# A change to a kernel

A Trainium2 kernel in Tile. Each change is traced through the code before it is run; then its result is given, and at the end why.

## The inputs

From the reference program:

~~~python
D_MODEL = 1024
BATCH = 1
SEQ = 512
DEPTH = 2
GRID_W = 64
CTX_LEN = 256
EPS = 1e-6
ROPE_BASE = 10000.0
ATTN_BLOCK = 128
A_HEADS = 4
A_DK = 128
A_DV = 128
A_WIDTH = A_HEADS * A_DK
HGRN_CHUNK = 16
B_HEADS = 4
B_HALF = 64
B_DV = 2 * B_HALF
B_WIDTH = B_HEADS * B_DV
EVEN_IN = 5 * A_WIDTH + 3 * B_WIDTH
C_HEADS = 16
C_KV_HEADS = 4
C_HEAD_DIM = 64
C_WINDOW = 128
ODD_IN = (C_HEADS + 2 * C_KV_HEADS) * C_HEAD_DIM
N_EXPERTS = 16
N_GROUPS = 4
EXPERTS_PER_GROUP = N_EXPERTS // N_GROUPS
TOP_K = 2
D_EXPERT = 1024
MOE_BLOCK = 128
N_EVEN = (DEPTH + 1) // 2
N_ODD = DEPTH // 2
kernel_name = 'hybrid_hgrn2_diffattn_swa_groupmoe_dit'
F32 = jnp.float32
_drawn_inputs = setup_inputs
def setup_inputs(seed: int = 0) -> dict:
    key = jax.random.key(seed)
    ks = jax.random.split(key, 24)
    d = D_MODEL
    nrm = jax.random.normal
    return {
        'x': nrm(ks[0], (BATCH, SEQ, d), F32),
        'c': nrm(ks[1], (BATCH, d), F32),
        'ctx': nrm(ks[2], (BATCH, CTX_LEN, d), F32),
        'c_ctx': nrm(ks[3], (d,), F32),
        'ada_w': nrm(ks[4], (DEPTH, d, 6 * d), F32) * (0.5 * d ** -0.5),
        'ada_b': nrm(ks[5], (DEPTH, 6 * d), F32) * 0.02,
        'norm_mix_g': 1.0 + 0.02 * nrm(ks[6], (DEPTH, d), F32),
        'norm_ffn_g': 1.0 + 0.02 * nrm(ks[7], (DEPTH, d), F32),
        'even_w_in': nrm(ks[8], (N_EVEN, d, EVEN_IN), F32) * d ** -0.5,
        'even_w_out': nrm(ks[9], (N_EVEN, A_WIDTH + B_WIDTH, d), F32) * (A_WIDTH + B_WIDTH) ** -0.5,
        'hgrn_lb_logits': 0.1 * nrm(ks[10], (DEPTH + 1, 2, A_WIDTH), F32),
        'hgrn_onorm_g': 1.0 + 0.02 * nrm(ks[11], (N_EVEN, A_DV), F32),
        'diff_lambda': 0.1 * nrm(ks[12], (N_EVEN, 4, B_HALF), F32),
        'diff_subln_g': 1.0 + 0.02 * nrm(ks[13], (N_EVEN, B_DV), F32),
        'odd_w_qkv': nrm(ks[14], (N_ODD, d, ODD_IN), F32) * d ** -0.5,
        'odd_w_out': nrm(ks[15], (N_ODD, C_HEADS * C_HEAD_DIM, d), F32) * (C_HEADS * C_HEAD_DIM) ** -0.5,
        'swa_sink': 0.5 * nrm(ks[16], (N_ODD, C_HEADS), F32),
        'router_w': nrm(ks[17], (d, N_EXPERTS), F32) * d ** -0.5,
        'router_b': 0.01 * nrm(ks[18], (N_EXPERTS,), F32),
        'moe_w_gate': nrm(ks[19], (DEPTH, N_EXPERTS, d, D_EXPERT), F32) * d ** -0.5,
        'moe_w_up': nrm(ks[20], (DEPTH, N_EXPERTS, d, D_EXPERT), F32) * d ** -0.5,
        'moe_w_down': nrm(ks[21], (DEPTH, N_EXPERTS, D_EXPERT, d), F32) * D_EXPERT ** -0.5,
        'final_norm_g': 1.0 + 0.02 * nrm(ks[22], (d,), F32),
    }
def setup_inputs(seed=0):
    import zlib
    import numpy as np
    out = dict(_drawn_inputs(seed))
    spreads = {}
    factors = {'norm_mix_g': 2.731,
     'hgrn_lb_logits': 8.0,
     'hgrn_onorm_g': 3.161,
     'diff_subln_g': 3.577,
     'swa_sink': 64.0,
     'final_norm_g': 8.117}
    for name, (base, spread) in spreads.items():
        noise = np.random.default_rng([zlib.crc32(name.encode()), seed]).standard_normal(out[name].shape)
        drawn = base * np.exp(spread * noise) if base else spread * noise
        out[name] = __import__('jax').numpy.asarray(drawn.astype(out[name].dtype))
    for name, factor in factors.items():
        out[name] = (out[name] * factor).astype(out[name].dtype)
    return out
~~~

## The kernel

This version passes the check below. Parts that the changes do not touch are left out, as marked.

~~~python
from contextlib import ExitStack, nullcontext
import numpy as np
import concourse.bass as bass
import concourse.tile as tile
from concourse import mybir
from concourse.bass import ds
FT = mybir.dt.float32
FR = mybir.dt.float32r
BF = mybir.dt.bfloat16
I32 = mybir.dt.int32
U8 = mybir.dt.uint8
AF = mybir.ActivationFunctionType
OP = mybir.AluOpType
# ... lines 14 to 16 left out
D = 1024
SEQ = 512
CTX = 256
NT = 6
NL = 4
EPS = 1e-6
NE = 16
# ... lines 24 to 32 stand in the diff
        ranks = sorted(range(1, 16), key=lambda s: (-sum(sizes[s]), s))
        self.order = [15] + [ranks.index(s) for s in range(1, 16)]
# ... lines 35 to 43 stand in the diff
    Plan([(128,)] * 3 + [(64,), (128,)] * 6 + [(64,)]),
]
def const_arrays():
    c = {}
# ... lines 48 to 86 left out
def body(tc, a):
    nc = tc.nc
    V, S, G, T = nc.vector, nc.scalar, nc.gpsimd, nc.tensor
    off = const_arrays()[2]
    def row_bc(ap, n, offset=0):
        return bass.AP(tensor=ap.tensor, offset=ap.offset + offset, ap=[[0, 128], [1, n]])
    with ExitStack() as top:
        cp = top.enter_context(tc.tile_pool(name="const", bufs=1))
        dp = top.enter_context(tc.tile_pool(name="dram", bufs=1, space=DRAM))
        rawp = top.enter_context(tc.tile_pool(name="raw", bufs=4))
        wp = top.enter_context(tc.tile_pool(name="wp", bufs=4))
        wx = top.enter_context(tc.tile_pool(name="wx", bufs=1))
# ... lines 99 to 107 left out
        zero = cp.tile([128, 8], FT, name="zero")
        V.memset(zero, 0.0)
        nbs = [x.nb for x in PLANS]
        YD = dp.tile([(max(nbs) + OVMAX) * 128, D], FT, name="YD")
# ... lines 112 to 120 left out
        def load_raw(ap, pool=None, eng=nc.sync, order=False):
            shape = list(ap.shape)
            n = int(np.prod(shape[1:]))
            raw = (pool or rawp).tile([128, 2048], FT, name="raw", tag="w" if pool is wx else "raw")
            v = raw[:, :n]
            if len(shape) < 4:
                if len(shape) == 3:
                    v = v.rearrange("p (a b) -> p a b", a=shape[1])
                i = eng.dma_start(v, ap)
                if order or eng is not nc.sync:
                    tc.keep_in_program_order(i)
            else:
                v = v.rearrange("p (a b c) -> p a b c", a=shape[1], b=shape[2])
                for i in range(shape[2]):
                    nc.sync.dma_start(v[:, :, i], ap[:, :, i])
            return v
        newest, after = [None], []
        nsplit, raw_in_wx = [0], [False]
        def split(raw):
            k, n = raw.shape[1], int(np.prod(raw.shape[2:]))
            step = min(k, 1024 // n)
            out = []
            for k0 in range(0, k, step):
                src = raw[:, k0:k0 + step]
                nsplit[0] += 1
                if nsplit[0] % 5 == 0 and not raw_in_wx[0]:
                    t = wx.tile([128, 2048], FR, name="w")
                    parts = [t[:, x:x + step * n] for x in (0, 1024)]
                else:
                    parts = [wp.tile([128, 1024], FR, name=x)[:, :step * n] for x in ("wh", "wl")]
                if len(raw.shape) == 4:
                    v = [x.rearrange("p (k a b) -> p k a b", k=step, a=raw.shape[2]) for x in parts]
                else:
                    v = [x.rearrange("p (k a) -> p k a", k=step) for x in parts]
                S.activation(v[0], src, AF.Copy)
                with tc.issue_after(after[0].ins) if after else nullcontext():
                    newest[0] = V.tensor_sub(v[1], src, v[0].bitcast(FT))
                f = [x.rearrange("p (k a) -> p k a", k=step) for x in parts]
                out += [(f[0][:, i], f[1][:, i]) for i in range(step)]
            return out
        def finish(gen):
            while True:
                try:
                    next(gen)
                except StopIteration as e:
                    return e.value
# ... lines 167 to 170 left out
        def conditioning():
            with tc.tile_pool(name="cnd", bufs=1) as p, tc.tile_pool(name="cndp", bufs=1, space=PSUM) as pp:
# ... lines 173 to 181 left out
        def ada_group(pool, acc, li, grp, burst=2, bufs=2):
# ... lines 183 to 193 left out
            raws = [load_raw(w[:, k:k + 1]) for k in range(min(burst, 4))]
            kb = 7 if li and burst == 2 else 1
            row = pool.tile([128, 512], FT, name="mrow", bufs=bufs)
            for k in range(8):
                if k % burst == 0:
                    ps = acc()
                raw = raws.pop(0)
# ... lines 201 to 207 left out
                ahead = k + min(burst, 4)
# ... lines 209 to 217 left out
            src = row if burst < 8 else ps
# ... lines 219 to 226 left out
        def mod_bc(pool, li, part, v, name, bufs=None):
# ... lines 228 to 243 left out
                pt = pp.tile([128, 512], FT, name="acc").rearrange("p (a b) -> p a b", a=4)
# ... lines 245 to 256 left out
        def ada_first(pool, acc, li, burst=2, bufs=2):
# ... lines 258 to 289 left out
        def doubled(pool, k, n, bufs=None):
# ... lines 291 to 302 left out
        def even_mixer(modT1, streams):
            w_in = a["even_w_in"][0].rearrange("(k p) n -> p k n", p=128)
            with ExitStack() as es:
                hp = es.enter_context(tc.tile_pool(name="eh", bufs=1))
                wc = es.enter_context(tc.tile_pool(name="ec", bufs=2))
# ... lines 308 to 314 left out
                    return pp.tile([128, 512], FT, name="acc")
# ... lines 316 to 592 left out
                def b_at(ex, r, k0, n):
                    at = wk.tile([128, 768], FT, name="at")
# ... lines 595 to 617 left out
                def b_out(xs, x_in, acc, wo):
                    ws = [split(load_raw(w_out[:, 4:8, 512 * c:512 * c + 512])) for c in range(2)]
                    yrs = {}
                    def load(t):
                        if t < NT:
                            yrs[t] = wo.tile([128, 512], FT, name="yr")
                            S.dma_start(yrs[t], YC[128 * t:128 * t + 128, 512:])
                            x_in(t)
# ... lines 626 to 645 left out
                with tc.tile_pool(name="eb", bufs=2, reuse_waits="tile") as wk:
                    vts, qTs, kTs, parts, ys = {}, {}, {}, {}, {}
                    last = 4 * NT
                    def proj(j):
# ... lines 650 to 662 left out
                        parts[j] = b_parts(ps, vts[h], t)
                    def turn(j):
                        h, t = divmod(j, NT)
                        if j >= last:
                            return
                        if t == 0:
                            qTs[h] = wk.tile([128, 2, 768], FR, name="qT")
                            kTs[h] = wk.tile([128, 2, 2, 768], FR, name="kT")
                        b_turn(parts.pop(j), qTs[h], kTs[h], t)
# ... lines 672 to 678 stand in the diff
                            G.dma_start(YD[128 * b:128 * b + 128, :], YD[128 * clear[0]:128 * clear[0] + 128, :])
                    proj(0)
                    for j in range(1, NT + 1):
                        proj(j)
                        turn(j - 1)
                    gen = a_proj(0, None, wk, True)
                    def ada_early():
                        for grp in (1, 2):
                            yield from ada_group(wk, acc, 0, grp, bufs=1)
                        modT1.append((yield from ada_first(wk, acc, 1, bufs=1)))
                    ada = ada_early()
                    nxt = b_scores(qTs[0], kTs[0], 0)
                    for j in range(last):
                        h, t = divmod(j, NT)
                        if t == 0:
                            ys[h] = wc.tile([128, NT, 128], FT, name="ya", bufs=1)
                        at = b_at(*nxt)
# ... lines 696 to 720 left out
                with tc.tile_pool(name="ea", bufs=2, reuse_waits="tile") as wk:
# ... lines 722 to 730 left out
                    for h in range(4):
                        cur, nxt = nxt, []
                        if h < 3:
                            y = wc.tile([128, NT, 128], FT, name="ya", bufs=1)
                            gen = a_proj(h + 1, nxt, wk)
                        else:
                            h0.release()
                            xs, x_in = streams()
                            wo = tc.alloc_tile_pool(name="wo", bufs=2, side="right")
                            y = wo.tile([128, NT, 128], FT, name="y3", bufs=1)
                            gen = b_out(xs, x_in, acc, wo)
# ... lines 742 to 797 left out
        def odd_mixer(xs, raws, combine, modT, yT_pool):
            w = a["odd_w_qkv"][0].rearrange("(k p) n -> p k n", p=128)
            with ExitStack() as es:
# ... lines 801 to 811 left out
                    ps = pp.tile([128, 512], FT, name="acc")
# ... lines 813 to 816 left out
                def load(c, eng=nc.sync):
                    return [load_raw(w[:, 4 * kh:4 * kh + 4, 512 * c:512 * c + 512], eng=eng) for kh in range(2)]
                def parts(raws):
                    return [x for raw in raws for x in split(raw)]
# ... lines 821 to 825 left out
                        pt = pp.tile([128, 512], FT, name="acc")
# ... lines 827 to 832 left out
                    pt = pp.tile([128, 512], FT, name="acc")
# ... lines 834 to 837 left out
                with tc.tile_pool(name="qpp", bufs=4, space=PSUM) as pp:
                    with tc.tile_pool(name="qc", bufs=2) as wk:
# ... lines 840 to 859 left out
                    qp_ = es.enter_context(tc.tile_pool(name="qq", bufs=1))
                    qq = qp_.tile([128, NL, 1024], FT, name="qq")
                    with tc.tile_pool(name="qr", bufs=2) as wk:
# ... lines 863 to 880 left out
                    return pp.tile([128, 512], FT, name="acc")
# ... lines 882 to 884 left out
                def scores(u, i):
                    G, t = divmod(u, NL)
                    h = 4 * G + i
                    b0, b1 = span(u)
                    nb = b1 - b0 + 1
# ... lines 890 to 939 left out
                for u in range(4 * NL):
                    G, t = divmod(u, NL)
                    b0, b1 = span(u)
                    blocks = [4, 5] + list(range(b0, b1 + 1))
# ... lines 944 to 947 left out
                    for j in range(nk + 2):
                        if j < nk:
# ... lines 950 to 952 left out
                            at = wk.tile([128, 512], FT, name="at", bufs=4)
# ... lines 954 to 960 left out
                        if j < 4 and u + 1 < 4 * NL:
                            scores(u + 1, j)
                        b = j - 2
                        if b >= 0:
                            for i in range(2):
                                T.matmul(po[64 * i:64 * i + 64], vt[:, blocks[b], 64 * G:64 * G + 64],
                                         ats[b].rearrange("p (j i q) -> p j i q", j=2, i=2)[:, :, i], start=b == 0,
                                         stop=b == nk - 1, tile_position=(0, 64 * i))
                    next(ada, None)
                    V.tensor_mul(yT[:, 2 * G:2 * G + 2, 128 * t:128 * t + 128], po, rb.rearrange("p (j q) -> p j q", j=2))
                    soft.pop(u)
                    if t in (1, 2) and G < 3:
# ... lines 973 to 984 stand in the diff
                G.indirect_dma_start(out=y, out_offset=None, in_=YD[:, :], compute_op=OP.add if c or one else OP.bypass,
                                     in_offset=bass.IndirectOffsetOnAxis(ap=ix[c][:, t:t + 1], axis=0))
            def spread(o, cols):
# ... lines 988 to 993 left out
            def gates():
                if one:
                    g2.append(keep.tile([128, D], FT, name="g210", tag="xh0"))
                    spread(g2[0], gcol[:, :8])
                    return
                for v in range(2):
                    g2.append(keep.tile([128, D], FT, name=f"g2{li}{v}", tag=("xh0", "xl0")[v]))
                    S.dma_start(g2[v], row_bc(MOD[li], D, v * 6 * D + 5 * D))
            wg, wu, wd = (a[n][li] for n in ("moe_w_gate", "moe_w_up", "moe_w_down"))
            H = dp.tile([nt * 128, D], FT, name=f"H{li}")
            sh = [128, nt, 16]
            dsi = [keep.tile([128, nt], I32, name=f"dsi{li}{c}") for c in range(2)]
            dse = [keep.tile([128, nt], I32, name=f"dse{li}{c}") for c in range(2)]
            raw_in_wx[0] = True
            with ExitStack() as es:
                kp = es.enter_context(tc.tile_pool(name=f"mk_{li}", bufs=1))
                psum = es.enter_context(tc.tile_pool(name=f"mps{li}", bufs=6, space=PSUM))
                def tp(shape):
                    return psum.tile(shape, FT, name="tp", bufs=2)
                def acc():
                    return psum.tile([128, 512], FT, name="acc")
                NBT = NB + OVMAX
                if one:
                    gcol = kp.tile([128, 16], FT, name="gcol")
                esi = kp.tile([128, 16], I32, name="esi")
                eoi = kp.tile([128, 16], I32, name="eoi")
# ... lines 1020 to 1028 stand in the diff
                    i = G.indirect_dma_start(out=xg[:rows], out_offset=None, in_=H[:, :], in_offset=bass.IndirectOffsetOnAxis(ap=ix, axis=0))
                    if not in_loop:
                        tc.keep_in_program_order(i)
# ... lines 1032 to 1041 stand in the diff
                    v = src.rearrange("p (u x j) -> p u j x", x=128, j=2)
                    for i in range(k):
                        T.transpose(pt[:, i], v[:, i // 2, i % 2], ident[:m, :m])
                    return pt
                def parts(pt, oh, ol):
                    S.activation(oh, pt, AF.Copy)
                    V.tensor_sub(ol, pt, oh.bitcast(FT))
# ... lines 1049 to 1060 stand in the diff
                        late.setdefault((step, pe), []).append(fn)
                    def do(step, pe):
                        for fn in late.pop((step, pe), []):
                            fn()
                    def gather(p, first, step):
                        b, m = p["b"], p["m"]
                        def get():
# ... lines 1068 to 1075 stand in the diff
                            p["ix"] = (rowi if m == 128 else again[m][:, 0])[:, b:b + 1]
                            p["xg"] = fetch(rowi[:m, b:b + 1], p["n"] % 2 == 0, m)
                        def turn(q):
# ... lines 1079 to 1085 stand in the diff
                        def store(q):
                            if m < 128:
                                p["x"] = wk2.tile([128, 8, m], FT, name="xn", tag="xh" if one else "xn", bufs=1)
                                halves(p["x"], p["pt"])
                            else:
                                parts(p["pt"], *(p[x][:, 4 * q:4 * q + 4] for x in ("xh", "xl")))
                        at(first, False, get)
                        for q in range(2 if m == 128 else 1):
                            at(step + q, True, lambda q=q: turn(q))
                            at(step + 1 + q, False, lambda q=q: store(q))
                    slots, n = [], 0
# ... lines 1097 to 1103 stand in the diff
                    total = 12 * len(slots)
                    ahead, raws, regs = {}, {}, {}
                    def expert(s):
# ... lines 1107 to 1109 left out
                        return e
                    def load(u, eng=nc.sync, order=False):
                        s, q = divmod(u, 12)
# ... lines 1113 to 1123 stand in the diff
                    def unit(u):
                        if u not in raws:
                            raws[u] = ahead.pop(u) if u in ahead else load(u)
                        return raws[u]
                    def weights(i):
                        s, q = divmod(i, 12)
                        m, kh, c = q // 2 % 2, q % 2, q // 4
                        if slots[s][0]["m"] < 128:
                            return [], [unit(i)]
                        if q >= 8:
                            return split(unit(i)), [unit(i)]
                        if in_loop:
                            return split(part(m, kh, c)), []
                        rs = [unit(12 * s + 4 * m + 2 * kh + x) for x in range(2)]
                        return [w for r in rs for w in split(r[:, :, 512 * c:512 * c + 512])], rs
                    def hidden(p, c, step):
                        pg, pu = p["ps"]
                        def vec():
                            if c == 0:
                                p["h"] = [wk.tile([128, 8, 128], FR, name=x, bufs=1) for x in ("hh", "hl")]
                            sg = wk.tile([128, 512], FT, name="sg", bufs=1 if one else 2)
                            S.activation(sg, pg, AF.Silu)
                            V.tensor_mul(sg, sg, pu)
                            p["sg"] = sg
                        def turn():
                            p["pt"] = turned(p["sg"])
                        at(step, False, vec)
                        at(step, True, turn)
                        at(step + 1, False, lambda: parts(p["pt"], *(x[:, 4 * c:4 * c + 4] for x in p["h"])))
                    def hidden_thin(p, step):
                        pg, pu = p["ps"]
                        m = p["m"]
                        def vec():
                            sg = wk.tile([128, 512], FT, name="sg", bufs=1 if one else 2)[:, :8 * m]
                            S.activation(sg, pg[:, :8 * m], AF.Silu)
                            V.tensor_mul(sg, sg, pu[:, :8 * m])
                            p["sg"] = sg
                        def turn():
                            p["pt"] = turned(p["sg"])
                        def store():
                            p["h"] = wk.tile([128, 8, m], FT, name="hn", tag="hh" if one else "hn", bufs=1)
                            halves(p["h"].rearrange("p (r i) t -> p i r t", r=128 // m), p["pt"].rearrange("p i (r t) -> p i r t", t=m))
                        if step is None:
                            vec()
                            turn()
# ... lines 1169 to 1180 left out
                    def pick(p, step):
                        def vec():
                            rf = p["ix"]
                            if p["m"] == 128:
                                rf = wk.tile([128, 1], FT, name="rf", bufs=1)
                                V.tensor_copy(rf, p["ix"])
                            p["P"] = wk.tile([128, 512], FT, name="P", tag="sg", bufs=1 if one else 2)
                            for t in EARLY:
                                V.tensor_scalar(p["P"][:, 128 * t:128 * t + 128], C("iota"), 128.0 * t, rf[:, 0:1], OP.add, OP.is_equal)
# ... lines 1190 to 1195 left out
                    def y_tile():
                        return wk2.tile([128, 8, 128], FT, name="y", bufs=1 if one else 2).rearrange("p a b -> p (a b)")
# ... lines 1198 to 1200 left out
                            V.scalar_tensor_tensor(y[rows, at_], po, p["sw"][rows], g2[0][rows, cs], OP.mult, OP.mult)
# ... lines 1202 to 1216 left out
                    def direct(p, step):
                        def vec():
                            p["y"] = gated(p)
                            if not one:
                                store_rows(p, weighted(p))
                        def add():
                            for t in EARLY:
                                for _, rows, at_, cs in pieces(p):
# ... lines 1225 to 1227 left out
                                    V.tensor_add(xs[t][:, cs], xs[t][:, cs], ps)
                                if one:
                                    finale(t)
                        at(step, False, vec)
                        at(step, True, add)
                    def result(p, step):
# ... lines 1234 to 1239 stand in the diff
                                if in_loop:
                                    gather(p, -lead, -lead + 3)
                                else:
# ... lines 1243 to 1249 stand in the diff
                    if not in_loop:
                        for eng, us in zip((nc.sync, G), AHEAD[li]):
                            for u in us:
                                ahead[u] = load(u, eng, True)
                    ws = weights(0)
                    for i in range(total + 2):
# ... lines 1256 to 1258 left out
                        if i < total:
# ... lines 1260 to 1263 left out
                            last = s == len(slots) - 1
# ... lines 1265 to 1270 left out
                            for p in ps_:
                                if p["m"] == 128:
                                    for k, (wh, wl) in enumerate(split_):
                                        if q < 8:
                                            kk = 4 * kh + k
                                            mm3(p["ps"][m], p["xh"][:, kk], p["xl"][:, kk], wh, wl, kk == 0, kk == 7)
# ... lines 1277 to 1281 left out
                                elif not whole or not 4 <= q < 8:
                                    for x, raw in enumerate(as_is):
                                        for j in range(2):
                                            kk = (4 * kh + 2 * x if whole and q < 8 else 2 * (q % 4)) + j
                                            o = p["ps"][(m if whole else q // 4) if q < 8 else 0]
                                            thin(o, (p["x"] if q < 8 else p["h"])[:, kk], raw[:, j], kk == 0, kk == 7)
                            for p in ps_:
                                if p["m"] == 128 and q in (3, 7):
                                    hidden(p, c, i + 1)
                                elif p["m"] < 128 and q == (3 if whole else 7):
                                    if whole:
# ... lines 1293 to 1302 stand in the diff
                with ExitStack() as rs:
                    rp = rs.enter_context(tc.tile_pool(name=f"rt{li}", bufs=1))
                    hs = rs.enter_context(ExitStack())
# ... lines 1306 to 1313 left out
                    for t in range(nt):
                        V.memset(val[:, :, t, 0], float(128 * t))
# ... lines 1316 to 1389 left out
                    for x, bufs in enumerate(ROOM[li]):
                        room.append(tc.alloc_tile_pool(name=f"mr{li}{x}", bufs=bufs, side="right", reuse_waits="tile"))
# ... lines 1392 to 1462 left out
                    ix = kp.tile([128, 1], I32, name="ix0")
# ... lines 1464 to 1474 left out
                    es_ = tt(inner(rank), outer(C(f"order{li}")), OP.is_equal, q3)
                    V.tensor_copy(esi, red(tt(es_, inner(e16), OP.mult, q3), OP.add, q2))
                    eq = tt(outer(rank), inner(e16), OP.is_equal, q3)
                    base = red(tt(eq, inner(C(f"base{li}")), OP.mult, q3), OP.add, q2)
                    alloc = red(tt(eq, inner(C(f"alloc{li}")), OP.mult, q3), OP.add, q2)
                    ov = tt(cn, alloc, OP.subtract, q2)
                    top = tt(alloc, base, OP.add, q2)
                    s6 = [128, 16, 6]
                    om = stt(e16[:, None, :6].to_broadcast(s6), 128.0, ov[:, :, None].to_broadcast(s6), OP.mult, OP.is_lt, s6)
                    ovb = red(om, OP.add, q2)
                    ovs = red(tt(inner(ovb), tt(outer(e16), inner(e16), OP.is_gt, q3), OP.mult, q3), OP.add, q2)
                    ove = tt(ovs, ovb, OP.add, q2)
                    V.tensor_copy(nov, ove[:, 15:16])
# ... lines 1488 to 1494 stand in the diff
                    de = tt(de, base[:, None, :].to_broadcast(sh), OP.add)
                    n2 = [128, 2, nt]
                    dst = tl(n2)
                    for c in range(2):
                        red(tt(ohs[c], de, OP.mult), OP.add, [128, nt], dst[:, c])
                        V.tensor_copy(dsi[c], dst[:, c])
                        V.tensor_scalar(dse[c], dst[:, c], float(ZERO), None, OP.min)
# ... lines 1502 to 1512 left out
                    gen = run([(lambda s=s: nc.sync.value_load(esi[0:1, s:s + 1], min_val=0, max_val=15)) if s else 0 for s in range(16)],
# ... lines 1514 to 1523 left out
                    row = stt(red(ge, OP.add, [128, 2 * nt]), -128.0, dv, OP.mult, OP.add, [128, 2 * nt])
# ... lines 1525 to 1527 left out
                    n4 = [128, 2 * nt, NBT, 5]
                    pv = hq.tile(n4, BF, name="pv")
                    V.tensor_tensor(pv, ohb[:, :, :, None].to_broadcast(n4),
                                    val.rearrange("p c t i -> p (c t) i")[:, :, None, :].to_broadcast(n4), OP.mult)
                    tb = tp([128, NBT, 5])
                    for i in range(2 * nt):
                        T.matmul(tb, ohr[:, i], pv[:, i], start=i == 0, stop=i == 2 * nt - 1)
                    tbs = tl([128, NBT, 2])
# ... lines 1536 to 1593 stand in the diff
                    ys[u] = wk.tile([128, D], FT, name="yg", bufs=4)
                for c in range(2):
                    for u in new:
                        fetch_y(u, c, ys[u], dsi)
                if t not in EARLY:
                    V.tensor_mul(ys[t], ys[t], g2[t // NL])
                    V.tensor_add(xs[t], xs[t], ys[t])
# ... lines 1601 to 1612 left out
        xs = [None] * NT
        def streams():
            xp = tc.alloc_tile_pool(name="xs", bufs=1, side="right")
            top.callback(xp.release)
            xcp.append(tc.alloc_tile_pool(name="xc", bufs=1, side="right"))
            for t in range(NT):
                xs[t] = (xp if t < NL else xcp[0]).tile([128, D], FT, name=f"xs{t}")
            return xs, lambda t: S.dma_start(xs[t], x_src(t))
        wo, y3, gains = even_mixer(modT1, streams)
        keep = top.enter_context(tc.tile_pool(name="keep", bufs=1))
        def tiles(t):
            return slice(128 * t, 128 * t + 128)
        def y_of(yT, yp):
            def f(wk, t, q):
                yh, yl = (x[:, 4 * q:4 * q + 4] for x in yp[t])
                if (t, q) not in done:
                    done.append((t, q))
                    src = yT[:, 4 * q:4 * q + 4, tiles(t)]
                    S.activation(yh, src, AF.Copy)
                    V.tensor_sub(yl, src, yh.bitcast(FT))
                return yh, yl
            done = []
            return f
# ... lines 1636 to 1642 stand in the diff
            dump("x2_0", NT)
            xcp[0].release()
            yTp.append(tc.alloc_tile_pool(name="yT", bufs=1, side="right"))
            yTp.append(yTp[0].tile([128, 8, 512], FT, name="yT"))
            return yTp[1]
        odd_mixer(xs, raws, combine0, modT1[0], yT_pool)
        yp = tc.alloc_tile_pool(name="yp", bufs=1, side="right")
        y_get = y_of(yTp[1], [[yp.tile([128, 8, 128], FR, name=f"{x}{t}") for x in ("yTh", "yTl")] for t in range(NL)])
        w1 = a["odd_w_out"][0].rearrange("(k p) n -> p k n", p=128)
        ffn(
            1, NL, xs, keep,
            lambda acc, wk: project_out(1, NL, lambda kh, cs: load_raw(w1[:, 4 * kh:4 * kh + 4, cs]), y_get, lambda t, cs: None, xs, acc, wk),
# ... lines 1655 to 1658 left out
def kernel(**inputs):
# ... lines 1660 to 1663 left out
    consts, masks, _ = const_arrays()
# ... lines 1665 to 1673 left out
~~~

## The check

Each version is built for the chip and then run in the instruction-level simulator with its race detector on. The run must end, and the outputs must be finite and agree with the reference within bounds. A version can fail by a data race, a semaphore race, a deadlock, NaN or inf, wrong values, a read of memory that it has not written, or a refusal by the build. The simulator fills memory that was never written with NaN and refuses most reads of bytes that still belong to an earlier tile. Tile gives a tile its slot at its first write; tiles of one tag take their slots in the order in which the code first writes them, while other ready work may be reordered; a deadlock over slots is found when the kernel is built.

## Change 1, to the kernel above

~~~diff
--- before.py
+++ after.py
@@ -24,9 +24,11 @@
 OVMAX = 12
 ROOM = [(5, 1, 3), (2, 4, 1, 3)]
 BRIEF = [True, False]
-FIRST = ["00009111333112", "009311002222444"]
+FIRST = ["000091113331100009111112", "009311002222444"]
 ROUND = ["00009111112", "009311002222444"]
 AHEAD = [(range(11), range(11, 12)), (range(12), range(0))]
+LOOP_AFTER = [[*range(12, 20)], [*range(12, 18), 19, 20]]
+LOOP_POOL = [2, 3]
 class Plan:
     def __init__(self, sizes):
         self.sizes = sizes
@@ -35,9 +37,10 @@
         self.base, self.alloc, self.blocks = np.zeros(16), np.zeros(16), []
         self.nb = 0
         for s in range(16):
-            self.base[self.order[s]] = 128 * self.nb
+            b = self.nb + (OVMAX if s == 15 else 0)
+            self.base[self.order[s]] = 128 * b
             self.alloc[self.order[s]] = sum(sizes[s])
-            self.blocks.append([self.nb + x for x in range(len(sizes[s]))])
+            self.blocks.append([b + x for x in range(len(sizes[s]))])
             self.nb += len(sizes[s])
 PLANS = [
     Plan([(128,)] * 5 + [(128, 32)] + [(128,)] * 2 + [(64,)] + [(128,)] * 2 + [(128, 32)] + [(128,)] * 3 + [(64,)]),
@@ -672,7 +675,7 @@
                     z = wk.tile([128, 768], FT, name="z", tag="at")[:, :256]
                     G.memset(z, 0.0)
                     thin = {b for x in PLANS for bs, ms in zip(x.blocks, x.sizes) for b, m in zip(bs, ms) if m < 128}
-                    clear = sorted(thin | set(range(min(nbs), max(nbs) + OVMAX)))
+                    clear = sorted(thin | set(range(min(nbs) - 1, max(nbs) + OVMAX)))
                     G.dma_start(YD[128 * clear[0]:128 * clear[0] + 128, :].rearrange("p (a b) -> p a b", a=4), z[:, None, :].to_broadcast([128, 4, 256]))
                     def clear_next(n):
                         for b in clear[1 + 2 * n:3 + 2 * n]:
@@ -973,12 +976,12 @@
                         keys(G + 1, t - 1)
                     if u + 2 < 4 * NL:
                         queries(u + 2)
-        def ffn(li, nt, xs, keep, project, after_project, before_loop):
+        def ffn(li, nt, xs, keep, project, after_project, at_end):
             plan = PLANS[li]
             NB = plan.nb
             one = nt <= NL
-            EARLY = range(nt if one else 2)
-            ZERO = (NB - 1) * 128
+            EARLY = range(NL)
+            ZERO = (NB - 1 + OVMAX) * 128
             g2 = []
             ys = {}
             def fetch_y(t, c, y, ix):
@@ -1020,9 +1023,9 @@
                 nov = kp.tile([128, 1], I32, name="nov")
                 rowi = kp.tile([128, NBT], I32, name="rowi")
                 roww = kp.tile([128, NBT], FT, name="roww")
-                tab = kp.tile([128, 2, NB], FT, name="tab")
+                tab = kp.tile([128, 2, NBT], FT, name="tab")
                 sizes = sorted({m for x in plan.sizes for m in x if m < 128})
-                again = {m: kp.tile([128, 2, NB], FT, name=f"again{m}") for m in sizes}
+                again = {m: kp.tile([128, 2, NBT], FT, name=f"again{m}") for m in sizes}
                 x0 = [keep.tile([128, 8, 128], FR, name=x + str(li), tag=x) for x in ("xh0", "xl0")]
                 def fetch(ix, other=False, rows=128):
                     xg = keep.tile([128, D], FT, name=f"xg{li}", tag="xl0") if other else kp.tile([128, D], FT, name="xg")
@@ -1032,10 +1035,8 @@
                     return xg
                 in_loop = False
                 room = [rawp]
-                def unit(ap, u, eng, order):
-                    n = len(FIRST[li])
-                    pool = 0 if in_loop else int(FIRST[li][u] if u < n else ROUND[li][(u - n) % len(ROUND[li])])
-                    return load_raw(ap, wx if pool == 9 else room[1 + one if in_loop else pool], eng, order)
+                def loop_pool():
+                    return room[LOOP_POOL[li]]
                 def turned(src):
                     m, k = src.shape[0], src.shape[1] // 128
                     pt = tp([128, k, m])
@@ -1049,12 +1050,13 @@
                 def halves(dst, src):
                     n = src.shape[1] // 2
                     S.activation(dst[:, :n], src[:, :n], AF.Copy)
-                    V.tensor_copy(dst[:, n:], src[:, n:])
+                    newest[0] = V.tensor_copy(dst[:, n:], src[:, n:])
                 def thin(ps, x, w, start, stop):
                     m = x.shape[1]
                     n = 8 * m
                     for r in range(128 // m):
                         T.matmul(ps[m * r:m * r + m, :n], x, w[:, n * r:n * r + n], start=start, stop=stop, tile_position=(0, m * r))
+                early_units = []
                 def run(experts, blocks, sizes):
                     late = {}
                     def at(step, pe, fn):
@@ -1068,8 +1070,8 @@
                             if in_loop:
                                 p["ix"] = wk.tile([128, 1], I32, name="ix")
                                 p["sw"] = wk.tile([128, 1], FT, name="sw")
-                                V.tensor_copy(p["ix"], rowi[:, ds(b + NB, 1)])
-                                V.tensor_copy(p["sw"], roww[:, ds(b + NB, 1)])
+                                V.tensor_copy(p["ix"], rowi[:, ds(b + NB - 1, 1)])
+                                V.tensor_copy(p["sw"], roww[:, ds(b + NB - 1, 1)])
                                 p["xg"] = fetch(p["ix"][:, 0:1])
                                 return
                             p["sw"] = (roww if m == 128 else again[m][:, 1])[:, b:b + 1]
@@ -1079,7 +1081,10 @@
                             if m < 128:
                                 p["pt"] = turned(p["xg"][:m])
                                 return
-                            if q == 0:
+                            if q == 0 and in_loop:
+                                p["xh"] = keep.tile([128, 8, 128], FR, name=f"xhl{li}", tag="xl0")
+                                p["xl"] = wk2.tile([128, 8, 128], FR, name="xll", tag="y", bufs=1 if one else 2)
+                            elif q == 0:
                                 for x in ("xh", "xl"):
                                     p[x] = wk2.tile([128, 8, 128], FR, name=x, bufs=1 if one else 2)
                             p["pt"] = turned(p["xg"][:, 512 * q:512 * q + 512])
@@ -1097,7 +1102,7 @@
                     for s in range(len(experts)):
                         slots.append([])
                         for b, m in zip(blocks[s], sizes[s]):
-                            r0 = (b + NB) * 128 if in_loop else b * 128
+                            r0 = (b + NB - 1) * 128 if in_loop else b * 128
                             row = (lambda i, k, r0=r0: ds(r0, 128)) if in_loop else (lambda i, k, r0=r0: slice(r0 + i, r0 + i + k))
                             slots[-1].append(dict(b=b, m=m, n=n, row=row))
                             n += 1
@@ -1113,11 +1118,11 @@
                         w = (wg, wu, wd)[q // 4][ds(expert(s), 1)].rearrange("o (u p j) n -> p (o u) (j n)", p=128, j=2)
                         k = len(FIRST[li])
                         pool = 0 if in_loop else int(FIRST[li][u] if u < k else ROUND[li][(u - k) % len(ROUND[li])])
-                        raw = load_raw(w[:, q % 4], wx if pool == 9 else room[1 + one if in_loop else pool], eng, order)
+                        raw = load_raw(w[:, q % 4], loop_pool() if in_loop else wx if pool == 9 else room[pool], eng, order)
                         return raw.rearrange("p (j n) -> p j n", j=2)
                     def part(m, kh, c):
                         w = (wg, wu)[m][ds(expert(0), 1)].rearrange("o (u p j) n -> p (o u) j n", p=128, j=2)
-                        raw = room[1 + one].tile([128, 2048], FT, name="raw", tag="raw").rearrange("p (k n) -> p k n", k=4)
+                        raw = loop_pool().tile([128, 2048], FT, name="raw", tag="raw").rearrange("p (k n) -> p k n", k=4)
                         for x in range(2):
                             nc.sync.dma_start(raw[:, 2 * x:2 * x + 2], w[:, 2 * kh + x, :, 512 * c:512 * c + 512])
                         return raw
@@ -1234,6 +1239,8 @@
                         at(step, False, lambda: store_rows(p, (gated if one else weighted)(p)))
                     lead = 6
                     turns = [0]
+                    if not in_loop:
+                        early_units.append(lambda us: ahead.update({u: load(u) for u in us}))
                     for s, ps_ in enumerate(slots):
                         for x, p in enumerate(ps_):
                             if p["n"] == 0:
@@ -1243,7 +1250,7 @@
                                     p.update(sw=roww[:, p["b"]:p["b"] + 1], xh=x0[0], xl=x0[1])
                                 continue
                             turns.append(12 * s - 5 + 2 * x if one else max(12 * s - 5 + 2 * x, 10))
-                            gather(p, turns[-3] + 2 if p["n"] > 2 else 4 if p["n"] == 1 else 9, turns[-1])
+                            gather(p, turns[-3] + 2 if p["n"] > 2 else 4 if p["n"] == 1 else 13, turns[-1])
                     for step in range(-lead, 0):
                         do(step, False)
                         do(step, True)
@@ -1293,10 +1300,10 @@
                                         hidden_thin(p, i + 1)
                                     else:
                                         at(i, True, lambda p=p: hidden_thin(p, None))
-                                elif q == 9 and last:
+                                elif q == 9 and last and not in_loop:
                                     pick(p, i + 1)
                                 elif q == 11:
-                                    (direct if last else result)(p, i + 1)
+                                    (direct if last and not in_loop else result)(p, i + 1)
                             ws = nws
                         do(i, True)
                         yield
@@ -1488,7 +1495,7 @@
                     eo = red(tt(inner(ove), outer(e16), OP.is_le, q3), OP.add, q2)
                     V.tensor_scalar(eoi, eo, 15.0, None, OP.min)
                     x1 = tl(q2)
-                    V.tensor_scalar(x1, ovs, 128.0, float(NB * 128), OP.mult, OP.add)
+                    V.tensor_scalar(x1, ovs, 128.0, float((NB - 1) * 128), OP.mult, OP.add)
                     ovo = tt(x1, top, OP.subtract, q2)
                     ge = tt(tt(pos, alloc[:, None, :].to_broadcast(sh), OP.is_ge), ovo[:, None, :].to_broadcast(sh), OP.mult)
                     de = tt(ge, pos, OP.add)
@@ -1536,58 +1543,63 @@
                     V.tensor_copy(tbs, tb[:, :, :2])
                     V.tensor_add(rowi, tbs[:, :, 0], tbs[:, :, 1])
                     V.tensor_reduce(roww, tb[:, :, 2:], AX.X, OP.add)
-                    V.tensor_add(tab[:, 0], tbs[:, :NB, 0], tbs[:, :NB, 1])
-                    V.tensor_copy(tab[:, 1], roww[:, :NB])
+                    V.tensor_copy(tab[:, 0], rowi)
+                    V.tensor_copy(tab[:, 1], roww)
                 wk = es.enter_context(tc.tile_pool(name=f"mw{li}", bufs=2, reuse_waits="tile"))
-                first = 0 if one else 8
-                for _ in range(first):
-                    next(gen)
+                done = 2
+                def steps(to):
+                    nonlocal done
+                    for _ in range(to - done):
+                        next(gen)
+                    done = to
+                if BRIEF[li]:
+                    steps(10)
                 for m in sizes:
                     rep = wk.tile([128, 512], FT, name="rep", tag="sg", bufs=1 if one else 2)[:, :128]
                     V.tensor_copy(rep.rearrange("p (r m) -> p r m", m=m), ident[:, None, :m].to_broadcast([128, 128 // m, m]))
-                    pd = tp([128, 2, NB])
+                    pd = tp([128, 2, NBT])
                     T.matmul(pd, rep, tab, start=True, stop=True)
                     V.tensor_copy(again[m], pd)
                 if BRIEF[li]:
                     room[-1].release()
                 wk2 = es.enter_context(tc.tile_pool(name=f"mv{li}", bufs=1, reuse_waits="tile"))
                 if one:
-                    for _ in range(8):
-                        next(gen)
+                    steps(10)
                     gates()
-                for _ in range(12 * 15 - first - 8 * one):
-                    next(gen)
+                steps(11)
+                early_units[0](LOOP_AFTER[li])
+                steps(12)
+                n_ov = nc.values_load(nov[0:1, 0:1], min_val=0, max_val=OVMAX)
+                in_loop = True
+                with tc.For_i(0, n_ov, 1) as j:
+                    finish(run([lambda: nc.sync.value_load(eoi[0:1, ds(j, 1)], min_val=0, max_val=15)], [[j]], [(128,)]))
+                in_loop = False
                 if not one:
+                    steps(12 * 15)
                     gates()
-                for _ in range(4):
-                    next(gen)
+                steps(12 * 15 + 2)
+                tc.keep_in_program_order(G.dma_start(YD[ZERO:ZERO + 1, :].rearrange("o (p x) -> (o p) x", p=128), zero))
+                for c in range(2):
+                    for t in EARLY:
+                        if not one and not c:
+                            ys[t] = wk2.tile([128, 8, 128], FT, name="ye", tag=("xh", "xl")[t % 2], bufs=2).rearrange("p a b -> p (a b)")
+                        fetch_y(t, c, xs[t] if one else ys[t], dse)
                 if one:
                     g2.append(keep.tile([128, D], FT, name="fg", tag="xl0"))
                     spread(g2[1], gcol[:, 8:])
-                tc.keep_in_program_order(G.dma_start(YD[ZERO:ZERO + 1, :].rearrange("o (p x) -> (o p) x", p=128), zero))
-                for c in range(2):
-                    if c and not one:
-                        for _ in range(5):
-                            next(gen)
-                        before_loop()
-                    for t in EARLY:
-                        if not one and not c:
-                            ys[t] = wk2.tile([128, 8, 128], FT, name="ye", tag=("xh", "xl")[t], bufs=1 if one else 2).rearrange("p a b -> p (a b)")
-                        fetch_y(t, c, xs[t] if one else ys[t], dse)
-                if not one:
-                    before_loop()
-                    for t in EARLY:
+                else:
+                    for t in EARLY[2:]:
+                        G.tensor_mul(ys[t], ys[t], g2[0])
+                        G.tensor_add(xs[t], xs[t], ys[t])
+                    steps(12 * 15 + 9)
+                    at_end()
+                    at_end()
+                    for t in EARLY[:2]:
                         with tc.issue_after(newest[0].ins):
                             V.tensor_mul(ys[t], ys[t], g2[0])
+                            V.tensor_add(xs[t], xs[t], ys[t])
                 finish(gen)
-                if not one:
-                    for t in EARLY:
-                        V.tensor_add(xs[t], xs[t], ys[t])
-                n_ov = nc.values_load(nov[0:1, 0:1], min_val=0, max_val=OVMAX)
-                in_loop = True
                 raw_in_wx[0] = False
-                with tc.For_i(0, n_ov, 1) as j:
-                    finish(run([lambda: nc.sync.value_load(eoi[0:1, ds(j, 1)], min_val=0, max_val=15)], [[j]], [(128,)]))
             def combine(t, wk):
                 new = [u for u in range(t, min(t + 4, nt)) if u not in ys and u not in EARLY]
                 for u in new:
@@ -1636,7 +1648,7 @@
         wq = a["odd_w_qkv"][0].rearrange("(k p) n -> p k n", p=128)
         raws = []
         def qkv_ahead():
-            raws.append(load_raw(wq[:, 4 * len(raws):4 * len(raws) + 4, 1024:], eng=G))
+            raws.append(load_raw(wq[:, 4 * len(raws):4 * len(raws) + 4, 1024:]))
         combine0 = ffn(0, NT, xs, keep, lambda acc, wk: a_out(wo, y3, gains[:, 0:1], xs, acc, wk),
                        lambda: (dump("x1_0", NT), wo.release()), qkv_ahead)
         def yT_pool():
~~~

### Trace

1. Hunks in diff order.
 - Constants: longer `FIRST[0]`, new `LOOP_AFTER` and `LOOP_POOL`.
 - `Plan`: slot 15 moves to block NB-1+OVMAX, and overflow blocks start at NB-1.
 - `clear`: range start lowered by one.
 - `ffn`: `EARLY` is four tiles in both layers; `ZERO` moves.
 - `tab`, `again`, `pd`: NB becomes NBT.
 - `loop_pool()` replaces `room[1 + one]`. `halves` sets `newest`. `early_units` is new.
 - Gather: loop rows at b+NB-1. The loop's `xh` goes to keep tag "xl0", its `xl` to wk2 tag "y". The n==2 gather moves from step 9 to 13.
 - In the loop, `result` replaces `direct`, without `pick`.
 - The `For_i` moves from the end to after `steps(12)`, followed by fetches and GpSimd multiply and add.
 - `qkv_ahead` loads on sync.

2. Block indices. Plan 0 has 14 single slots and 2 double ones, so NB=18; plan 1 has NB=16. Slot 15 sits at block 29 and 27. Overflow uses 17..28 and 15..26. YD has 18+12=30 blocks, so block 29 fits. An overflow row is `de = pos + (x1 - top) + base = x1 + pos - alloc`, with x1 = 128*(NB-1+ovs). This matches `r0 = (b + NB - 1) * 128` and the `rowi` column. Closed.

3. Is any newly read YD row left uncleared? The old list was {3,5,6,7,9,11,13,15} plus 16..29. The new thin sets are {6,9,13,29} and {3,5,7,9,11,13,27}, joined with 15..29. Both give the same 22 blocks. Closed by `range(min(nbs) - 1, ...)`.

4. `ZERO` is row 29*128 in layer 0 and 27*128 in layer 1, the first row of slot 15. `dse` clamps only slot 15's rows there, and `direct` adds those. Overflow rows are below ZERO, so the early fetch takes them from YD, where the loop's `result` stored them. Slot 14's result is queued at step 180; `steps(12*15+2)` runs it before the fetch. No row is counted twice or lost.

5. Tables. `pd` is [128,2,30], 60 fp32 columns, within one bank. `again[m][:, :, 29]` exists. `P` is [128,512], and four tiles of 128 fill it exactly. `V.tensor_copy(tab[:, 0], rowi)` converts int32 to fp32; the integers are small. Closed.

6. Does `done = 2` disagree with the old count? The old text ran `first = 8` nexts before the `rep` copies in layer 0; `steps(10)` also runs 8. In layer 1 the old `range(8)` again equals `steps(10)`. So two nexts stand in left-out lines, and `steps(12)` leaves iterations 0..11 run. If none stood there, iterations 0..9 would have run.

7. Weights across the loop. `FIRST[0]` has 24 digits; unit 23 is the first main one in pool 2, while layer 0's early units 12..19 use pools 1, 0, 9. In layer 1, unit 18 maps to pool 3 and is skipped by `LOOP_AFTER[1]`. The one-buffer loop pools are therefore empty. `weights(12)` may hold two `wh`/`wl` pairs out of four. The loop's split needs two pairs at a time, and they return after its matmuls. Closed.

8. PSUM across the loop. Slot 0's two output accumulators wait for step 12, so four of six "acc" banks remain. The loop needs two for gate/up, two for the next half, and reuses the first two for the output. In layer 0, n=1 turns at 10 and 11 and stores its second half at 12, which holds one of two "tp" banks; the loop can alternate on the other. Closed.

9. SBUF tags in the loop. "hh"/"hl" of slot 0 are last read at i=11. Tag "xl0" held `x0[1]`, last read at i=7, and the n==2 gather at step 13 now comes after the loop. Tag "y" in wk2: slot 0's `y` is made at step 12, after the loop, and the loop's own `y` follows the last read of `xll` at q=7. Those three close.

10. Is the loop tile `xg` free? The loop calls `p["xg"] = fetch(p["ix"][:, 0:1])`, so `other` is False and the tile is `kp.tile([128, D], FT, name="xg")`. `kp` has `bufs=1`. Main blocks with odd n take the same tag through `p["n"] % 2 == 0`. The dates of the odd gathers must be worked out.

11. Layer 0. `turns` starts [0]. n=1 appends max(7,10)=10. n=2 appends 19. n=3 appends 31 and its gather is at `turns[-3] + 2` = 10+2 = 12, which is iteration 12, after the loop. The tile of n=1, fetched at 4, is last read by the transpose at step 11. The slot is free at the loop.

12. Layer 1. nt=4, so `one` is true and the append is `12 * s - 5 + 2 * x`. n=1 (slot 1): turns=[0,7], fetch at 4, transposes at 7 and 8. n=2 (slot 2): turns=[0,7,19], fetch at 13. n=3 (slot 3, sizes (64,)): turns=[0,7,19,31], so `turns[-3]` is 7 and the fetch is at 9. Step 9 lies before `steps(12)`, and on the shorter reading of step 6 it has still run.

13. What holds n=3's tile? `p["xg"] = fetch(rowi[:m, b:b+1], p["n"] % 2 == 0, m)` with n=3 writes the single `kp` "xg" slot. Its reader is `p["pt"] = turned(p["xg"][:m])`, queued at step 31. The main generator is suspended at step 12 while `For_i` is traced, so that transpose stands after the loop in the code.

14. Can order rescue it? First writes of one tag go in code order, and n=3's write is before the loop. Its DMA is also under `keep_in_program_order`. The loop's indirect DMA then needs the slot, the slot is released only after the step-31 transpose, and that transpose cannot run until the loop is passed. No second buffer and no alternate tag exists on this path. This is a cycle over slots, independent of `n_ov`, because the loop body is built either way. The old code reached the loop only after `finish(gen)`, when n=3 and all later blocks had been read.

15. Remaining places. The early `ys` tiles in layer 0 need two slots each of "xh" and "xl"; slot 14 last reads these at i=175, before 182. `G.tensor_mul` and `G.tensor_add` touch SBUF only, which suits the Trainium skill's "GPSIMD Engine Reference", where the engine has no PSUM access. At 189 the two `rawp` tiles leave two of four slots for units 190 and 191, which recycle after unit 189's read.

16. Weighing. Indices, clears, weight pools and PSUM all close. The one fault found is layer 1's "xg": fetched at step 9, read at 31, with a one-buffer demand from the loop at 12. It is certain on every schedule and should surface as a slot deadlock while the kernel is built, before any value is computed. The left-out lines around `do(i, False)` leave a small doubt.

Verdict before the run: it deadlocks (chance of passing: 8 in 100).

### Result

The version deadlocked.

~~~text
DeadlockException: Deadlock detected!
Tile wh_7195 (needed by I-7147, BassTileLoopBlock from kernel.py::1574) is waiting for a slot of tag 'wh' (without tag= or offset=, a tile's tag is its name) of pool 'wp' (bufs=4); only 2 of that tag's slots are held (by wh_7106, wh_7110), but this control-flow block can't start until as many are free as its body uses.
If the tiles on a line above must be live at the same time, raise bufs= for their tag or give some of them another tag.
  line 1682, in kernel: with tile.TileContext(nc) as tc:
~~~

## Trying a fix

`For_i` cannot start: `wp` has four `wh` slots, `wh_7106` and `wh_7110` hold two, and the body's splits use all four. Moving `For_i` to `steps(12)` set this off. By then iteration 11 has called `weights(12)`, two splits whose readers come after the loop; `wl` is held alike. Step 7 missed that the block reserves its slots whole. The same slip likely affects two "acc" tiles of slot 0, whose `result` waits for step 12, and in layer 0 one "tp" tile of n=1, stored at 12. Layer 1 has step 12's "xg" hold. The repair postpones only the split of unit 12, not its load, flushes step 12's vector work before the loop, and gathers n=3 at 13 or later.

~~~diff
--- before.py
+++ after.py
@@ -1141,5 +1141,13 @@
                             return split(part(m, kh, c)), []
                         rs = [unit(12 * s + 4 * m + 2 * kh + x) for x in range(2)]
-                        return [w for r in rs for w in split(r[:, :, 512 * c:512 * c + 512])], rs
+                        out = []
+                        def fill():
+                            for r in rs:
+                                out.extend(split(r[:, :, 512 * c:512 * c + 512]))
+                        if i == 12:
+                            at(i, "split", fill)
+                        else:
+                            fill()
+                        return out, rs
                     def hidden(p, c, step):
                         pg, pu = p["ps"]
@@ -1251,5 +1259,5 @@
                                 continue
                             turns.append(12 * s - 5 + 2 * x if one else max(12 * s - 5 + 2 * x, 10))
-                            gather(p, turns[-3] + 2 if p["n"] > 2 else 4 if p["n"] == 1 else 13, turns[-1])
+                            gather(p, max(turns[-3] + 2, 13) if p["n"] > 2 else 4 if p["n"] == 1 else 13, turns[-1])
                     for step in range(-lead, 0):
                         do(step, False)
@@ -1307,5 +1315,8 @@
                             ws = nws
                         do(i, True)
+                        if i == 11 and not in_loop:
+                            do(i + 1, False)
                         yield
+                        do(i + 1, "split")
                 with ExitStack() as rs:
                     rp = rs.enter_context(tc.tile_pool(name=f"rt{li}", bufs=1))
~~~

At the loop all four `wh` and `wl` slots, the six "acc" and two "tp" tiles, and layer 1's "xg" should be free. The list returned for unit 12 is filled on resumption, before its matmuls, and no new SBUF is taken. Layer 0's gather of n=3 shifts from 12 to 13, well before its transpose. The risk lies in the left-out lines of the iteration, which may inspect the list or hold further tiles, and in a later slot conflict hidden so far. Chance of passing: 66 in 100.

The patched version passed the check.

The run confirms that the patch cures the fault: with the two splits of `weights(12)` after the loop, the block can start. They split units 12 and 13, since `rs` holds both; the try's "split of unit 12" names only one of them. It was not run on a chip. That iteration 11 "has called `weights(12)`" rests on left-out lines, as do the "acc" and "tp" holds; no run tested the flush or the later gather alone. Given up are splitting units 12 and 13 ahead of the loop and layer 1's gather of n=3 at step 9. More `bufs` for `wp` would not answer layer 1's `xg` or the likely "acc" and "tp" holds.

## Why change 1 failed

The rule comes from the message: a control-flow block starts only when, for each tag its body uses, as many slots are free or already held by tiles that the body itself uses as its body uses, so the split tiles that the suspended generator still has to read count against it. Before the change `finish(gen)` stood ahead of `For_i`: every main weight set had its matmuls before the block in the code, and none was held across it.

On a chip. The build stops while the instructions are being ordered, so no program exists and nothing reaches a chip.

The trace in hindsight. Wrong cause, right outcome: steps 12 to 14 decided it with layer 1's `xg`, which the message does not name.

Step 7 is false: "The loop's split needs two pairs at a time, and they return after its matmuls. Closed." The block needs the body's `wh` slots free before it starts, and two of four `wh` were held.

Step 16 is false: "weight pools and PSUM all close"; `wp` did not.

Step 8's "the loop can alternate on the other" is likely false by the same rule, as the body likely uses both `tp` slots; no run tested it alone. Its "acc" count rests on left-out lines and was not tested alone either.

The `xg` hold (fetched at 9, read at 31) recounts correctly but was not run alone. The patched version lacks it: `max(turns[-3] + 2, 13)` puts that fetch after `steps(12)`.

To carry over. When a Tile control-flow block stands between the first write and the last use of other tiles, as in the middle of a suspended software pipeline, list for every tag its body uses the slots held by tiles whose last use comes after the block. Slots held by tiles that the body does not itself use, plus the slots that the body uses, must fit in `bufs`, because the block needs the slots of its own tiles before it starts.
